# S5 branch: state and output matmuls accumulate all split products in single-bank PSUM tiles, with direct evacuation

A Trainium2 kernel in Tile, reviewed for correctness before it was run.

## The reference

~~~python
import math
import jax, jax.numpy as jnp
from jax import lax
import numpy as np
D_MODEL = 1024
BATCH = 1
SEQ = 1024
DEPTH = 1
D_MIX = D_MODEL
SSM_WIDTH = D_MIX // 2
SSM_GROUP = 16
SSM_GROUPS = SSM_WIDTH // SSM_GROUP
SSM_STATE = 64
MLA_HEADS = 4
QK_NOPE = 128
QK_ROPE = 64
QK_DIM = QK_NOPE + QK_ROPE
V_HEAD = 128
MLA_WIDTH = MLA_HEADS * V_HEAD
Q_LORA = 256
KV_LORA = 128
PLE_DIM = 256
ROPE_THETA = 10000.0
Q_BLOCK = 128
LN_EPS = 1e-5
RMS_EPS = 1e-6
DT_MIN = 1e-3
DT_MAX = 1e-1
MAX_POS_OFFSET = 4096
DEEPNORM_ALPHA = (2 * DEPTH) ** 0.25
DEEPNORM_BETA = (8 * DEPTH) ** -0.25
IN_SPLITS = (SSM_WIDTH, SSM_WIDTH, Q_LORA, KV_LORA, QK_ROPE, MLA_WIDTH)
D_IN = sum(IN_SPLITS)
IN_SPLIT_POINTS = tuple(int(v) for v in np.cumsum(IN_SPLITS)[:-1])
kernel_name = "hymba_s5_mla_deepnorm_ple"
def layer_norm(x, g, b):
    xf = x.astype(jnp.float32)
    mu = jnp.mean(xf, axis=-1, keepdims=True)
    var = jnp.mean(jnp.square(xf - mu), axis=-1, keepdims=True)
    return ((xf - mu) * lax.rsqrt(var + LN_EPS)).astype(x.dtype) * g + b
def rms_norm(x, g):
    xf = x.astype(jnp.float32)
    return (xf * lax.rsqrt(jnp.mean(xf * xf, axis=-1, keepdims=True) + RMS_EPS)).astype(x.dtype) * g
def rope_tables(positions):
    inv_freq = 1.0 / (ROPE_THETA ** (jnp.arange(0, QK_ROPE, 2, dtype=jnp.float32) / QK_ROPE))
    ang = positions.astype(jnp.float32)[..., None] * inv_freq
    return jnp.cos(ang), jnp.sin(ang)
def rotary(x, cos, sin):
    xf = x.astype(jnp.float32)
    x1, x2 = jnp.split(xf, 2, axis=-1)
    return jnp.concatenate([x1 * cos - x2 * sin, x2 * cos + x1 * sin], axis=-1).astype(x.dtype)
def s5_branch(u, a_re, a_im, log_dt, b_re, b_im, c_re, c_im, d_skip, w_glu, b_glu):
    bsz, seqlen, _ = u.shape
    f32 = jnp.float32
    uf = u.astype(f32)
    ug = uf.reshape(bsz, seqlen, SSM_GROUPS, SSM_GROUP)
    a_re = a_re.astype(f32)
    a_im = a_im.astype(f32)
    dt = jnp.exp(log_dt.astype(f32))[:, None]
    mag = jnp.exp(dt * a_re)
    ab_re = mag * jnp.cos(dt * a_im)
    ab_im = mag * jnp.sin(dt * a_im)
    den = a_re * a_re + a_im * a_im
    nr = ab_re - 1.0
    k_re = (nr * a_re + ab_im * a_im) / den
    k_im = (ab_im * a_re - nr * a_im) / den
    bu_re = jnp.einsum('gpc,blgc->lbgp', b_re.astype(f32), ug)
    bu_im = jnp.einsum('gpc,blgc->lbgp', b_im.astype(f32), ug)
    x_re = k_re * bu_re - k_im * bu_im
    x_im = k_re * bu_im + k_im * bu_re
    a_seq_re = jnp.broadcast_to(ab_re, (seqlen, 1, SSM_GROUPS, SSM_STATE))
    a_seq_im = jnp.broadcast_to(ab_im, (seqlen, 1, SSM_GROUPS, SSM_STATE))
    def combine(left, right):
        al_re, al_im, bl_re, bl_im = left
        ar_re, ar_im, br_re, br_im = right
        return (al_re * ar_re - al_im * ar_im,
                al_re * ar_im + al_im * ar_re,
                ar_re * bl_re - ar_im * bl_im + br_re,
                ar_re * bl_im + ar_im * bl_re + br_im)
    _, _, h_re, h_im = lax.associative_scan(combine, (a_seq_re, a_seq_im, x_re, x_im), axis=0)
    y = (jnp.einsum('gcp,lbgp->blgc', c_re.astype(f32), h_re)
         - jnp.einsum('gcp,lbgp->blgc', c_im.astype(f32), h_im))
    y = y.reshape(bsz, seqlen, SSM_WIDTH) + d_skip.astype(f32) * uf
    y = jax.nn.gelu(y)
    y = y * jax.nn.sigmoid(y @ w_glu.astype(f32) + b_glu.astype(f32))
    return y.astype(u.dtype)
def mla_branch(cq, ckv, kr, cos, sin, q_norm_g, w_uq, kv_norm_g, w_ukv):
    bsz, seqlen, _ = cq.shape
    q = (rms_norm(cq, q_norm_g) @ w_uq).reshape(bsz, seqlen, MLA_HEADS, QK_DIM)
    q = jnp.concatenate([q[..., :QK_NOPE],
                         rotary(q[..., QK_NOPE:], cos[:, :, None, :], sin[:, :, None, :])], axis=-1)
    kv = (rms_norm(ckv, kv_norm_g) @ w_ukv).reshape(bsz, seqlen, MLA_HEADS, QK_NOPE + V_HEAD)
    k_nope, v = kv[..., :QK_NOPE], kv[..., QK_NOPE:]
    k_rope = rotary(kr, cos, sin)
    k = jnp.concatenate([k_nope, jnp.broadcast_to(k_rope[:, :, None, :],
                                                  (bsz, seqlen, MLA_HEADS, QK_ROPE))], axis=-1)
    scale = QK_DIM ** -0.5
    n_blocks = seqlen // Q_BLOCK
    q_blocks = q.reshape(bsz, n_blocks, Q_BLOCK, MLA_HEADS, QK_DIM).transpose(1, 0, 2, 3, 4)
    key_pos = jnp.arange(seqlen)
    def attend(args):
        qb, start = args
        s = jnp.einsum('bqhd,bkhd->bhqk', qb, k, preferred_element_type=jnp.float32) * scale
        q_pos = start + jnp.arange(Q_BLOCK)
        causal = key_pos[None, :] <= q_pos[:, None]
        s = jnp.where(causal, s, -jnp.inf)
        pr = jax.nn.softmax(s, axis=-1).astype(v.dtype)
        return jnp.einsum('bhqk,bkhd->bqhd', pr, v)
    out = lax.map(attend, (q_blocks, jnp.arange(n_blocks) * Q_BLOCK))
    return out.transpose(1, 0, 2, 3, 4).reshape(bsz, seqlen, MLA_WIDTH)
def setup_inputs(seed: int = 0) -> dict:
    key = jax.random.key(seed)
    ks = jax.random.split(key, 26)
    f32 = jnp.float32
    nrm = lambda k, shape, s: jax.random.normal(k, shape, f32) * s
    x = jax.random.normal(ks[0], (BATCH, SEQ, D_MODEL), f32)
    p = jax.random.normal(ks[1], (DEPTH, BATCH, SEQ, PLE_DIM), f32)
    offsets = jax.random.randint(ks[2], (BATCH, 1), 0, MAX_POS_OFFSET, dtype=jnp.int32)
    positions = (jnp.arange(SEQ, dtype=jnp.int32)[None, :] + offsets).astype(jnp.int32)
    ln_emb_g = 1.0 + nrm(ks[3], (D_MODEL,), 0.05)
    ln_emb_b = nrm(ks[4], (D_MODEL,), 0.02)
    w_in = nrm(ks[5], (DEPTH, D_MODEL, D_IN), D_MODEL ** -0.5)
    a_re = -0.5 * jnp.exp(nrm(ks[6], (DEPTH, SSM_GROUPS, SSM_STATE), 0.05))
    a_im = math.pi * jnp.arange(SSM_STATE, dtype=f32) + nrm(ks[7], (DEPTH, SSM_GROUPS, SSM_STATE), 0.05)
    log_dt = jax.random.uniform(ks[8], (DEPTH, SSM_GROUPS), f32, math.log(DT_MIN), math.log(DT_MAX))
    b_re = nrm(ks[9], (DEPTH, SSM_GROUPS, SSM_STATE, SSM_GROUP), (2 * SSM_GROUP) ** -0.5)
    b_im = nrm(ks[10], (DEPTH, SSM_GROUPS, SSM_STATE, SSM_GROUP), (2 * SSM_GROUP) ** -0.5)
    c_re = nrm(ks[11], (DEPTH, SSM_GROUPS, SSM_GROUP, SSM_STATE), SSM_STATE ** -0.5)
    c_im = nrm(ks[12], (DEPTH, SSM_GROUPS, SSM_GROUP, SSM_STATE), SSM_STATE ** -0.5)
    d_skip = nrm(ks[13], (DEPTH, SSM_WIDTH), 1.0)
    w_glu = nrm(ks[14], (DEPTH, SSM_WIDTH, SSM_WIDTH), SSM_WIDTH ** -0.5)
    b_glu = nrm(ks[15], (DEPTH, SSM_WIDTH), 0.02)
    q_norm_g = 1.0 + nrm(ks[16], (DEPTH, Q_LORA), 0.05)
    w_uq = nrm(ks[17], (DEPTH, Q_LORA, MLA_HEADS * QK_DIM), Q_LORA ** -0.5)
    kv_norm_g = 1.0 + nrm(ks[18], (DEPTH, KV_LORA), 0.05)
    w_ukv = nrm(ks[19], (DEPTH, KV_LORA, MLA_HEADS * (QK_NOPE + V_HEAD)), KV_LORA ** -0.5)
    w_out = nrm(ks[20], (DEPTH, D_MIX, D_MODEL), D_MIX ** -0.5 * DEEPNORM_BETA)
    w_pg = nrm(ks[21], (DEPTH, D_MODEL, D_MODEL), D_MODEL ** -0.5)
    w_pp = nrm(ks[22], (DEPTH, PLE_DIM, D_MODEL), PLE_DIM ** -0.5 * DEEPNORM_BETA)
    ln_g = 1.0 + nrm(ks[23], (DEPTH, D_MODEL), 0.05)
    ln_b = nrm(ks[24], (DEPTH, D_MODEL), 0.02)
    return {"x": x, "p": p, "positions": positions, "ln_emb_g": ln_emb_g, "ln_emb_b": ln_emb_b,
            "w_in": w_in, "a_re": a_re, "a_im": a_im, "log_dt": log_dt,
            "b_re": b_re, "b_im": b_im, "c_re": c_re, "c_im": c_im, "d_skip": d_skip,
            "w_glu": w_glu, "b_glu": b_glu, "q_norm_g": q_norm_g, "w_uq": w_uq,
            "kv_norm_g": kv_norm_g, "w_ukv": w_ukv, "w_out": w_out, "w_pg": w_pg,
            "w_pp": w_pp, "ln_g": ln_g, "ln_b": ln_b}
def reference(x, p, positions, ln_emb_g, ln_emb_b, w_in, a_re, a_im, log_dt,
              b_re, b_im, c_re, c_im, d_skip, w_glu, b_glu, q_norm_g, w_uq,
              kv_norm_g, w_ukv, w_out, w_pg, w_pp, ln_g, ln_b):
    x = layer_norm(x, ln_emb_g, ln_emb_b)
    cos, sin = rope_tables(positions)
    for i in range(DEPTH):
        z = x @ w_in[i]
        xs, gs, cq, ckv, kr, gm = jnp.split(z, IN_SPLIT_POINTS, axis=-1)
        ys = s5_branch(xs, a_re[i], a_im[i], log_dt[i], b_re[i], b_im[i], c_re[i], c_im[i],
                       d_skip[i], w_glu[i], b_glu[i]) * jax.nn.silu(gs)
        ym = mla_branch(cq, ckv, kr, cos, sin, q_norm_g[i], w_uq[i], kv_norm_g[i],
                        w_ukv[i]) * jax.nn.silu(gm)
        mix = jnp.concatenate([ys, ym], axis=-1) @ w_out[i]
        u = DEEPNORM_ALPHA * x + mix
        ple = jax.nn.sigmoid(u @ w_pg[i]) * (p[i] @ w_pp[i])
        x = layer_norm(u + ple, ln_g[i], ln_b[i])
    return x
_drawn_inputs = setup_inputs
def setup_inputs(seed=0):
    import zlib
    import numpy as np
    out = dict(_drawn_inputs(seed))
    spreads = {}
    factors = {'ln_emb_b': 2.891,
     'a_re': 64.0,
     'a_im': 64.0,
     'log_dt': 64.0,
     'b_re': 64.0,
     'b_im': 64.0,
     'c_re': 64.0,
     'c_im': 64.0,
     'b_glu': 200.0,
     'q_norm_g': 8.0,
     'kv_norm_g': 8.0,
     'ln_b': 2.849,
     'w_glu': 4.799}
    for name, (base, spread) in spreads.items():
        noise = np.random.default_rng([zlib.crc32(name.encode()), seed]).standard_normal(out[name].shape)
        drawn = base * np.exp(spread * noise) if base else spread * noise
        out[name] = __import__('jax').numpy.asarray(drawn.astype(out[name].dtype))
    for name, factor in factors.items():
        out[name] = (out[name] * factor).astype(out[name].dtype)
    return out
~~~

## The kernel before

This version passed the check below.

Parts that the change does not touch are left out, as marked.

~~~python
import math
from contextlib import ExitStack
import numpy as np
import concourse.bass as bass
import concourse.tile as tile
from concourse import mybir
from concourse._compat import with_exitstack
F32 = mybir.dt.float32
F32R = mybir.dt.float32r
I32 = mybir.dt.int32
AF = mybir.ActivationFunctionType
ALU = mybir.AluOpType
AX = mybir.AxisListType
PSUM = bass.MemoryType.PSUM
DRAM = bass.MemoryType.DRAM
P = 128
S = 1024
D = 1024
NK = D // P
H = 4
G = 32
CT = 8
NCH = S // CT
LN_EPS = 1e-5
RMS_EPS = 1e-6
ALPHA = 2.0 ** 0.25
SCALE = 192.0 ** -0.5
MASK = -1e30
MAGIC = 12582912.0
NU = 40
NHF = 12
# ... lines 32 to 39 left out
TWO_PI = _cw_parts(2 * math.pi, 9, 4)
LN2 = _cw_parts(math.log(2.0), 12, 2)
PI_LO = float(np.nextafter(np.float32(math.pi), np.float32(0)))
STEPS = {"gm": 0, "lat": 8, "gs": 16, "at": 24}
# ... lines 44 to 50 left out
LAT = [
# ... lines 52 to 56 left out
GLU = [
# ... lines 58 to 63 left out
SHIFT = [(S5, -350), (LAT, -750), (GLU, -1250)]
# ... lines 65 to 71 left out
class Plan:
    HOP = 0.2
    URGENT = 0.5
    COLD = 7.0
    BIAS = {"V": 0.5, "A": 0.0, "G": 0.0, "T": 0.0, "S": 0.0}
    def __init__(self, tc):
# ... lines 78 to 82 left out
        self.shift = 0
        self.urgent = False
        self.behind = ()
        self.real = {"V": nc.vector, "A": nc.scalar, "G": nc.gpsimd, "T": nc.tensor, "S": nc.sync}
        self.vector, self.scalar, self.gpsimd, self.tensor, self.sync, self.either = (
            _Engine(self, n) for n in ("V", "A", "G", "T", "S", "VG")
        )
        self.av = _Engine(self, "AV")
    def copy(self, engines, out, in_):
        kw = {"out": out, "in_": in_}
# ... lines 93 to 125 left out
    def record(self, ways, args=()):
# ... lines 127 to 143 left out
        }
        for aps, w in ((ins, False), (outs, True)):
            for ap in aps:
                name = ap.tensor.name
# ... lines 148 to 197 left out
    def shares(eng, method, out, ins):
        if eng == "G":
            return bool(ins)
        if eng != "V":
            return False
        sb = sum(x.space != PSUM for x in ins)
        if method in ("tensor_tensor", "tensor_tensor_scan", "scalar_tensor_tensor"):
# ... lines 205 to 336 left out
def trunk(ctx, tc, I, out):
    plan = Plan(tc)
    V, A, Gp, T, SY = plan.vector, plan.scalar, plan.gpsimd, plan.tensor, plan.sync
    VG, AV = plan.either, plan.av
    up = ctx.enter_context(tc.tile_pool(name="u", bufs=NU))
    hp = ctx.enter_context(tc.tile_pool(name="h", bufs=NHF))
    cp = ctx.enter_context(tc.tile_pool(name="c", bufs=1))
    sp = ctx.enter_context(tc.tile_pool(name="sm", bufs=2))
    psA = ctx.enter_context(tc.tile_pool(name="psA", bufs=2, space=PSUM))
    psB = ctx.enter_context(tc.tile_pool(name="psB", bufs=4, space=PSUM))
    dr = ctx.enter_context(tc.tile_pool(name="dr", bufs=1, space=DRAM))
# ... lines 348 to 351 left out
    def U(name, dt=F32, shape=(P, 1024)):
        return plan.own(up.tile(list(shape), dt, name=nm(name), tag="u"), "u", NU)
    def Hf(name, dt=F32, shape=(P, 512)):
        return plan.own(hp.tile(list(shape), dt, name=nm(name), tag="h"), "h", NHF)
    def C(name, shape, dt=F32):
        return cp.tile(list(shape), dt, name=nm(name), tag=nm(name))
    def SM(name, shape, dt=F32, bufs=2):
        return plan.own(sp.tile(list(shape), dt, name=nm(name), tag=name, bufs=bufs), "sm_" + name, bufs)
    def PA(name, shape=(P, 1024), dt=F32):
        return plan.own(psA.tile(list(shape), dt, name=nm(name), tag="A"), "A", 2)
    def PB(name, shape=(P, 512), dt=F32):
        return plan.own(psB.tile(list(shape), dt, name=nm(name), tag="B"), "B", 4)
# ... lines 364 to 373 left out
    def stt(o, a, s, b, op0, op1):
        V.scalar_tensor_tensor(out=o, in0=a, scalar=s, in1=b, op0=op0, op1=op1)
    def act(o, a, fn, scale=1.0, bias=None, accum=None):
        kw = {}
        if bias is not None:
# ... lines 379 to 381 left out
        A.activation(out=o, in_=a, func=fn, scale=scale, **kw)
    def cpy(e, o, a):
        plan.copy(e._name, o, a)
    def split(hi, lo, src, eh=AV, el=None):
        cpy(eh, hi, src)
        sub(lo, src, f(hi), el or (V if src.space == PSUM else VG))
    def mm(ps, a, b, st, sp_):
        T.matmul(ps, a, b, start=st, stop=sp_)
    def mm3(ps, ah, al, bh, bl, st, sp_):
        mm(ps, ah, bh, st, False)
        mm(ps, ah, bl, False, False)
        mm(ps, al, bh, False, sp_)
    def rsqrt(o, v, shape):
        i = SM("rs_i%d" % shape[-1], shape, I32, bufs=4)
# ... lines 396 to 418 left out
    def sincos(sn, cs, r, shape):
        ab = Hf("sc_a", shape=shape)
        stt(ab, r, -1.0, r, ALU.mult, ALU.max)
        ts(ab, ab, -1.0, ALU.mult, math.pi / 2, ALU.add)
        act(sn, r, AF.Sin)
        act(cs, ab, AF.Sin)
    def pexp(o, x, shape):
        z = SM("pe_z", shape, bufs=1)
# ... lines 427 to 456 left out
    d_xln = dr.tile([NK, P, S], F32, name="d_xln")
    d_pp = dr.tile([8, P, D], F32, name="d_pp")
    d_u = dr.tile([4, CT, P, NCH], F32, name="d_u")
    d_y = dr.tile([4, CT, P, NCH], F32, name="d_y")
    d_k = dr.tile([4, 15, 16, P], F32, name="d_k")
    d_gm = dr.tile([4, P, S], F32, name="d_gm")
    d_gs = dr.tile([4, P, CT, NCH], F32, name="d_gs")
# ... lines 464 to 468 left out
    def w_split(m):
        r = wq[m]
        h, l = U("wh", F32R, (P, NK, P)), U("wl", F32R, (P, NK, P))
        split(h, l, r)
        wq[m] = (h, l)
    wf, wqr, wuv = [], [], []
    def fold():
# ... lines 476 to 495 left out
        for k in range(2):
            ps = PA("fold", (P, H, 2, P))
            for h in range(H):
                s = slice(k * P, k * P + P)
                for x in (qh, ql):
                    mm(ps[:, h].rearrange("p a l -> p (a l)"), x[:, h, s], ks[:, h].rearrange("p a l -> p (a l)"), x is qh, x is ql)
            t = Hf("fold", shape=(P, H, P))
            cpy(A, t, ps[:, :, 1])
            add(t, t, ps[:, :, 0])
            act(wf[0][:, :, k], t, AF.Copy, scale=qg[:, k : k + 1])
            stt(wf[1][:, :, k], t, qg[:, k : k + 1], f(wf[0][:, :, k]), ALU.mult, ALU.subtract)
    wpt = [(U("pr"), U("ph", F32R), U("pl", F32R)) for _ in range(2)]
# ... lines 508 to 516 left out
    def pp_tile(t, c):
        if c == 0:
            ppo[t] = U("ppo")
        ps = PB("pp")
        s, r = slice(t * P, t * P + P), slice(c * 512, c * 512 + 512)
        for k in range(2):
            mm3(ps, ppt[k][1][:, s], ppt[k][2][:, s], wpt[k][1][:, r], wpt[k][2][:, r], k == 0, k == 1)
        cpy(A, ppo[t][:, r], ps)
        if c == 1:
            SY.dma_start(out=d_pp[t], in_=ppo[t])
# ... lines 527 to 533 left out
    def ln_norm(hf):
        plan.urgent = True
        w = (P, 4)
        mv = SM("mv4", (P, 4, 2))
# ... lines 538 to 546 left out
        for j in range(4):
            x = xn[hf * 4 + j]
            plan.affine("AV", x, x, r[:, j : j + 1], b[:, j : j + 1])
        plan.urgent = False
    def ln_half(hf):
        plan.urgent = True
        for k in range(NK):
            if hf == 0:
                xh[k], xl[k] = U("xh", F32R), U("xl", F32R)
            ps = PB("xt")
            for j in range(4):
                T.transpose(ps[:, j * P : j * P + P], xn[hf * 4 + j][:, k * P : k * P + P], ident)
            s = slice(hf * 512, hf * 512 + 512)
            t = Hf("xt")
            plan.affine("AV", t, ps, lneg[:, k : k + 1], lneb[:, k : k + 1])
            split(xh[k][:, s], xl[k][:, s], t)
            SY.dma_start(out=d_xln[k][:, s], in_=t)
        plan.urgent = False
    cos = C("cos", (P, 8, 32))
    sin = C("sin", (P, 8, 32))
# ... lines 567 to 578 left out
    def proj(m, hf):
        h, l = wq[m]
        ps = PB("z")
        s = slice(hf * 512, hf * 512 + 512)
        for k in range(NK):
            mm3(ps, h[:, k], l[:, k], xh[k][:, s], xl[k][:, s], k == 0, k == NK - 1)
        return ps
    def perm(ap):
        return ap.rearrange("p (n j) -> p j n", j=CT)
    xsT = {}
    def xs_tile(m, hf):
        ps = proj(m, hf)
        if hf == 0:
            xsT[m] = U("xs", shape=(P, CT, NCH))
        cpy(A, xsT[m][:, :, hf * 64 : hf * 64 + 64], perm(ps)[:, ::-1])
        if hf == 1:
            SY.dma_start(out=d_u[m].rearrange("i p n -> p i n"), in_=xsT[m])
    gs = {}
    def gs_tile(m, hf):
        ps = proj(4 + m, hf)
        if hf == 0:
            gs[m] = U("gs", shape=(P, CT, NCH))
        act(gs[m][:, :, hf * 64 : hf * 64 + 64], perm(ps), AF.Silu)
        if hf == 1:
            SY.dma_start(out=d_gs[m], in_=gs[m])
    gmt = {}
    def gm_tile(m, hf):
        ps = proj(8 + m, hf)
        if hf == 0:
            gmt[m] = U("gm")
        act(gmt[m][:, hf * 512 : hf * 512 + 512], ps, AF.Silu)
        if hf == 1:
            SY.dma_start(out=d_gm[m], in_=gmt[m])
    wt = []
    def wt_load():
        for k in range(4):
            r = U("wtr", shape=(P, 2, 448))
            SY.dma_start(out=r, in_=I["w_tm"][k])
            wt.append(r)
    def wt_split(k):
        h, l = U("wth", F32R, (P, 2, 448)), U("wtl", F32R, (P, 2, 448))
        split(h, l, wt[k])
        wt[k] = (h, l)
    Z = {}
    ssq = C("ssq", (P, 2, 8))
    def lat_tile(t):
        ps = PB("zl", (P, 448))
        s = slice(t * P, t * P + P)
        for k in range(NK):
            h, l = wt[k // 2]
            mm3(ps, xh[k][:, s], xl[k][:, s], h[:, k % 2], l[:, k % 2], k == 0, k == NK - 1)
        if t % 2 == 0:
            Z[t // 2, "p"] = U("Z", shape=(P, 2, 448))
        z = Z[t] = Z[t // 2, "p"][:, t % 2]
        cpy(A, z, ps)
        junk = Hf("junk", shape=(P, 256))
        act(junk, z[:, 0:256], AF.Square, accum=ssq[:, 0, t : t + 1])
        act(junk[:, 0:128], z[:, 256:384], AF.Square, accum=ssq[:, 1, t : t + 1])
    L = {}
    def lat_alloc():
        L["cq"] = [(U("cqh", F32R), U("cql", F32R)) for _ in range(2)]
        L["k"] = U("kh", F32R), U("kl", F32R)
        L["v"] = U("vh", F32R, (P, 8, P)), U("vl", F32R, (P, 8, P))
        L["kr"] = U("krh", F32R), U("krl", F32R)
        L["vn"] = U("vn", shape=(P, 8, P))
# ... lines 644 to 675 left out
    def lat_transpose(hf):
        kd = L.pop(("kd", hf))
        ss = slice(hf * 512, hf * 512 + 512)
        for k in range(2):
            ps = PB("cqt")
            for j in range(4):
                T.transpose(ps[:, j * P : j * P + P], Z[hf * 4 + j][:, k * P : k * P + P], ident)
            split(L["cq"][k][0][:, ss], L["cq"][k][1][:, ss], ps)
        ps = PB("ckt")
        for j in range(4):
            T.transpose(ps[:, j * P : j * P + P], L["vn"][:, hf * 4 + j], ident)
        split(L["k"][0][:, ss], L["k"][1][:, ss], ps)
        for c in range(2):
            ps = PB("krt", dt=F32R)
            for j in range(4):
                T.transpose(ps[:, j * P : j * P + P], kd[c][:, j].rearrange("p a b -> p (a b)"), identr)
            cpy(V, L["kr"][c][:, ss], ps)
    qr = {}
    qn = {}
    def q_rope(hf):
        qd = L["qd", hf] = [Hf("qd", F32R, (P, H, 2, 64)) for _ in range(4)]
        for j in range(4):
            t = hf * 4 + j
            ps = PB("qrp", (P, H, 64))
            for k in range(2):
                ch, cl = L["cq"][k]
                s = slice(t * P, t * P + P)
                mm3(ps, ch[:, s], cl[:, s], wqr[0][:, k], wqr[1][:, k], k == 0, k == 1)
            o = Hf("qro", shape=(P, H, 64))
            rotary(o, ps, t, H)
            split(qd[j][:, :, 0], qd[j][:, :, 1], o)
    def q_rope_t(hf):
        qd = L.pop(("qd", hf))
        for h in range(H):
            if hf == 0:
                qr[h] = U("qr", F32R)
            ps = PB("qrt", dt=F32R)
            for j in range(4):
                T.transpose(ps[:, j * P : j * P + P], qd[j][:, h].rearrange("p a b -> p (a b)"), identr)
            cpy(A if h % 2 else V, qr[h][:, hf * 512 : hf * 512 + 512], ps)
    def q_nope(h, hf):
        if hf == 0:
            qn[h] = U("qnh", F32R), U("qnl", F32R)
        ss = slice(hf * 512, hf * 512 + 512)
        ps = PB("qn")
        for k in range(2):
            ch, cl = L["cq"][k]
            mm3(ps, wf[0][:, h, k], wf[1][:, h, k], ch[:, ss], cl[:, ss], k == 0, k == 1)
        hi, lo = qn[h]
        act(hi[:, ss], ps, AF.Copy, scale=kvg)
        stt(lo[:, ss], ps, kvg, f(hi[:, ss]), ALU.mult, ALU.subtract)
    def mask_init():
# ... lines 728 to 735 left out
    def scores(h, qb):
        n = (qb + 1) * P
        q = slice(qb * P, qb * P + P)
        ps = PB("s") if n <= 512 else PA("s")
        kh, kl = L["k"]
        w = 512 if n % 512 != P else n // 2 if n > P else P
        for c in range(0, n, w):
            e = min(c + w, n)
            o = ps[:, c // w * 512 : c // w * 512 + e - c]
            mm3(o, qn[h][0][:, q], qn[h][1][:, q], kh[:, c:e], kl[:, c:e], True, False)
            mm(o, qr[h][:, q], L["kr"][0][:, c:e], False, False)
            mm(o, qr[h][:, q], L["kr"][1][:, c:e], False, True)
        p = U("p")
        mx = SM("mx", (P, 1), bufs=4)
# ... lines 750 to 757 left out
        sm = SM("rsum", (P, 1), bufs=4)
        act(p[:, :n], p[:, :n], AF.Exp, scale=SCALE, bias=mx, accum=sm)
        rc = SM("rrec", (P, 1), bufs=4)
        V.reciprocal(out=rc, in_=sm)
        ts(p[:, :n], p[:, :n], rc, ALU.mult, 1.0, ALU.mult, VG)
        return p
    def probs_t(h, j, p2):
# ... lines 765 to 768 left out
        for i, p in enumerate(p2):
            kb = 2 * j + 1 + i
            for b in range(0, kb, 4):
                e = min(b + 4, kb)
                ps = PB("pt", (P, 4, P))
                for k in range(b, e):
                    T.transpose(ps[:, k - b], p[:, k * P : k * P + P], ident)
# ... lines 776 to 778 left out
    def pv(h, j, pt):
        nk = 2 * j + 2
        ps = PB("o", (P, 256))
        vh, vl = L["v"]
        for k in range(nk):
            s = slice(P, 256) if k == nk - 1 else slice(0, 256)
            a, b = (x[:, k % 4, s] for x in pt[k // 4])
            mm3(ps[:, s], vh[:, k], vl[:, k], a, b, k == 0, k == nk - 1)
        oh, ol = Hf("oh", F32R, (P, 256)), Hf("ol", F32R, (P, 256))
        split(oh, ol, ps)
        return oh, ol
    def uv_out(h, j, o):
        if j == 0:
            ym[h] = U("ymh", F32R), U("yml", F32R)
            gmr[h] = U("gmr")
            SY.dma_start(out=gmr[h], in_=d_gm[h])
        ps = PB("uv", (P, 256))
        mm3(ps, wuv[0][:, h], wuv[1][:, h], o[0], o[1], True, True)
        s = slice(j * 256, j * 256 + 256)
        t = Hf("ymt", shape=(P, 256))
        mul(t, ps, gmr[h][:, s])
        split(ym[h][0][:, s], ym[h][1][:, s], t)
    K = {}
    def s5_params():
        W = 48
        are, aim, ldt = (load_c(n, (P, W)) for n in ("a_re", "a_im", "log_dt"))
        dt = C("dt", (P, W))
        pexp(dt, ldt, (P, W))
        ea, ang = C("ea", (P, 64)), C("eang", (P, 64))
        mul(ea[:, :W], dt, are)
        mul(ang[:, :W], dt, aim)
        for x in (ea, ang):
            V.tensor_scalar_mul(x[:, W:], x[:, G:W], 8.0)
        mg = C("mg", (P, 64))
        pexp(mg, ea, (P, 64))
        r, sn, cs = C("er", (P, 64)), C("esn", (P, 64)), C("ecs", (P, 64))
        reduce_angle(r, ang, (P, 64))
        sincos(sn, cs, r, (P, 64))
        K["rho"], K["c8"], K["s8"] = mg[:, W:], cs[:, W:], sn[:, W:]
        pr, pi = C("pr", (P, 9, G)), C("pi_", (P, 9, G))
        K["pr"], K["pi"] = pr, pi
        V.memset(pr[:, 0], 1.0)
        V.memset(pi[:, 0], 0.0)
        mul(pr[:, 1], mg[:, :G], cs[:, :G])
        mul(pi[:, 1], mg[:, :G], sn[:, :G])
        for w in (1, 2, 4):
            br, bi = (x[:, w : w + 1].to_broadcast([P, w, G]) for x in (pr, pi))
            xr, xi = pr[:, 1 : 1 + w], pi[:, 1 : 1 + w]
            orr, oi = pr[:, 1 + w : 1 + 2 * w], pi[:, 1 + w : 1 + 2 * w]
            t1, t2 = (Hf("pw", shape=(P, 4, G))[:, :w] for _ in range(2))
            mul(t1, xr, br)
            mul(t2, xi, bi)
            sub(orr, t1, t2)
            t1, t2 = (Hf("pw", shape=(P, 4, G))[:, :w] for _ in range(2))
            mul(t1, xr, bi)
            mul(t2, xi, br)
            add(oi, t1, t2)
        kr, ki, den, t, nr = (C("k", (P, G)) for _ in range(5))
        ar, ai = are[:, :G], aim[:, :G]
        mul(den, ar, ar)
        mul(t, ai, ai)
        add(den, den, t)
        V.reciprocal(out=den, in_=den)
        V.tensor_scalar_add(nr, pr[:, 1], -1.0)
        mul(kr, nr, ar)
        mul(t, pi[:, 1], ai)
        add(kr, kr, t)
        mul(kr, kr, den)
        mul(ki, pi[:, 1], ar)
        mul(t, nr, ai)
        sub(ki, ki, t)
        mul(ki, ki, den)
        sg, ng = C("sg", (P, 1)), C("ng", (P, 1))
        for x, top in ((sg, -1.0), (ng, 1.0)):
            Gp.memset(x[0:64], top)
            Gp.memset(x[64:P], -top)
        bx, by, cx, cy = (Hf("bc", shape=(P, G, 16)) for _ in range(4))
        for x, n in ((bx, "b_x"), (by, "b_y"), (cx, "c_x"), (cy, "c_y")):
            SY.dma_start(out=x, in_=I[n])
        bc = lambda v: v.unsqueeze(2).to_broadcast([P, G, 16])
        V.tensor_scalar_mul(by, by, sg)
        X, Y = Hf("X", shape=(P, G, 16)), Hf("Y", shape=(P, G, 16))
        t = Hf("xt", shape=(P, G, 16))
        mul(X, bx, bc(kr))
        mul(t, by, bc(ki))
        add(X, X, t)
        t = Hf("xt", shape=(P, G, 16))
        mul(Y, by, bc(kr))
        mul(t, bx, bc(ki))
        sub(Y, Y, t)
        CX, CY = Hf("CX", shape=(P, G, 16)), Hf("CY", shape=(P, G, 16))
        V.tensor_scalar_mul(CX, cx, ng)
        V.tensor_scalar_mul(CY, cy, -1.0)
        K.update(X=X, Y=Y, CX=CX, CY=CY)
        ch = U("cxh", F32R, (P, G, 2, 16))
        split(ch[:, :, 0], ch[:, :, 1], CX)
        K["cxs"] = ch
        ic = K["ic"] = C("ic", (P, 8, 160), F32R)
        cpy(AV, ic[:, :, 0:P], ident.unsqueeze(1).to_broadcast([P, 8, P]))
        dsk = Hf("dsk", shape=(16, G, 16))
        SY.dma_start(out=dsk, in_=I["d_skip"])
        mul(dsk, dsk, ident[0:16, 0:16].unsqueeze(1).to_broadcast([16, G, 16]))
        K["d"] = dsk
    def s5_phase(b):
        c, s = U("ec", shape=(P, 8, NCH)), U("es", shape=(P, 8, NCH))
        K["e", b] = c, s
        q = slice(b * 8, b * 8 + 8)
        V.memset(c[:, :, 0:1], 1.0)
        V.memset(s[:, :, 0:1], 0.0)
        wc, ws = K["c8"][:, q].unsqueeze(2), K["s8"][:, q].unsqueeze(2)
        n = 1
        while n < NCH:
            bc, bs = wc.to_broadcast([P, 8, n]), ws.to_broadcast([P, 8, n])
            t1, t2 = (Hf("ph", shape=(P, 8, 64))[:, :, :n] for _ in range(2))
            mul(t1, c[:, :, :n], bc)
            mul(t2, s[:, :, :n], bs)
            sub(c[:, :, n : 2 * n], t1, t2)
            mul(t1, c[:, :, :n], bs)
            mul(t2, s[:, :, :n], bc)
            add(s[:, :, n : 2 * n], t1, t2)
            n *= 2
            if n < NCH:
                wc2, ws2 = SM("w2c", (P, 8, 1)), SM("w2s", (P, 8, 1))
                t1 = SM("w2t", (P, 8, 1))
                mul(t1, ws, ws)
                mul(wc2, wc, wc)
                sub(wc2, wc2, t1)
                stt(ws2, wc, 2.0, ws, ALU.mult, ALU.mult)
                wc, ws = wc2, ws2
    M = {}
    def s5_mats(b):
        g8 = slice(b * 8, b * 8 + 8)
        pw = lambda x, m0: x[:, m0 : m0 + 8, g8].rearrange("p m g -> p g m").unsqueeze(3).to_broadcast([P, 8, CT, 16])
        bc = lambda x: x[:, g8].unsqueeze(2).to_broadcast([P, 8, CT, 16])
        def outer(x, y, m0):
            o, t = U("mo", shape=(P, 8, CT, 16)), U("mt", shape=(P, 8, CT, 16))
            mul(o, pw(K["pr"], m0), bc(x), Gp)
            mul(t, pw(K["pi"], m0), bc(y), Gp)
            add(o, o, t, Gp)
            return o
        bb = outer(K["X"], K["Y"], 0)
        bh, bl = U("bbh", F32R, (P, 8, P)), U("bbl", F32R, (P, 8, P))
        bbf = bb.rearrange("p g m c -> p g (m c)")
        split(bh, bl, bbf)
        yield
        wh, wl = U("wth", F32R, (P, 8, P)), U("wtl", F32R, (P, 8, P))
        cpy(AV, K["ic"][:, :, P:], K["cxs"][:, g8].rearrange("p g a c -> p g (a c)"))
        kt = SM("kt", (P, 2, 8, 2, 16), bufs=1)
        for g0 in (0, 3, 6):
            n = min(3, 8 - g0)
            ps = PA("wt", (P, 2, 512))
            for g in range(n):
                for a, x in enumerate((bh, bl)):
                    mm(ps[:, a, g * 160 : g * 160 + 160], x[:, g0 + g], K["ic"][:, g0 + g], True, True)
            v = ps[:, :, 0:480].rearrange("p a (g c) -> p a g c", c=160)[:, :, :n]
            for a, x in enumerate((wh, wl)):
                cpy(AV, x[:, g0 : g0 + n], v[:, a, :, 0:P])
                cpy(AV, kt[:, a, g0 : g0 + n], v[:, a, :, P:].rearrange("p g (a c) -> p g a c", a=2))
        kb = SM("kb", (P, 8, 16))
        add(kb, kt[:, 0, :, 1], kt[:, 1, :, 0], VG)
        add(kt[:, 1, :, 1], kt[:, 1, :, 1], kb, VG)
        add(kb, kt[:, 0, :, 0], kt[:, 1, :, 1], VG)
        add(kb[0:16], kb[0:16], K["d"][:, g8])
        yield
        SY.dma_start(out=d_k[b, 7:].rearrange("i c f -> (i c) f"), in_=kb.rearrange("p g c -> p (g c)"))
        tr = U("tr", shape=(P, CT, 8, 16))
        src = d_k[b].rearrange("i c f -> (i c) f")
        SY.dma_start(
            out=tr.rearrange("p j g c -> p j (g c)"),
            in_=bass.AP(tensor=src.tensor, offset=src.offset, ap=[[P, P], [16 * P, CT], [1, P]]),
        )
        vv = outer(K["CX"], K["CY"], 1)
        vh, vl = U("vvh", F32R, (P, 8, P)), U("vvl", F32R, (P, 8, P))
        split(vh, vl, vv.rearrange("p g m c -> p g (m c)"))
        th, tl = U("th", F32R, (P, 8, CT, 16)), U("tl", F32R, (P, 8, CT, 16))
        split(th, tl, tr.rearrange("p j g c -> p g j c"))
        th, tl = (x.rearrange("p g j c -> p g (j c)") for x in (th, tl))
        M[b] = dict(w=(wh, wl), v=(vh, vl), t=(th, tl))
        yield
    def s5_in(b):
        u = U("su", shape=(P, 8, NCH))
        SY.dma_start(out=u.rearrange("p g n -> p (g n)"), in_=d_u[b].rearrange("i (c g) n -> (i c) (g n)", g=8))
        M[b, "u"] = u
    def s5_usplit(b):
        u = M.pop((b, "u"))
        uu = [U("suu", F32R, (P, 4, 2, NCH)) for _ in range(2)]
        for q in range(2):
            split(uu[q][:, :, 0], uu[q][:, :, 1], u[:, q * 4 : q * 4 + 4])
        M[b]["u"] = uu
    def s5_state(b):
        re, im = Hf("re", shape=(P, 4, NCH)), Hf("im", shape=(P, 4, NCH))
        wh, wl = M[b]["w"]
        for q in range(2):
            ps = PA("w", (P, 4, 2, NCH))
            for g in range(4):
                o = ps[:, g].rearrange("p a n -> p (a n)")
                r = M[b]["u"][q][:, g].rearrange("p a n -> p (a n)")
                mm(o, wh[:, q * 4 + g], r, True, False)
                mm(o, wl[:, q * 4 + g], r, False, True)
            t = Hf("wt", shape=(P, 4, NCH))
            cpy(A, t, ps[:, :, 1])
            for par in range(2):
                for c, dst in enumerate((re, im)):
                    src = slice(64 * c, 64 * c + 64)
                    add(dst[64 * par : 64 * par + 64, 2 * q : 2 * q + 2], ps[src, par::2, 0], t[src, par::2])
        c, s = (x[:, 4 * (b % 2) : 4 * (b % 2) + 4] for x in K["e", b // 2])
        a, d, e = (Hf("rt", shape=(P, 4, NCH)) for _ in range(3))
        mul(a, re, c, VG)
        mul(d, im, s, VG)
        add(a, a, d, VG)
        mul(e, im, c, VG)
        mul(re, re, s, VG)
        sub(e, e, re, VG)
        for q in range(4):
            rho = K["rho"][:, 4 * b + q : 4 * b + q + 1].to_broadcast([P, NCH])
            for x in (a, e):
                V.tensor_tensor_scan(out=x[:, q], data0=rho, data1=x[:, q], initial=0.0, op0=ALU.mult, op1=ALU.add)
        hh = U("hh", shape=(P, 8, NCH))
        Gp.memset(hh[:, :, 0:1], 0.0)
        x1, x2, x3, x4 = (Hf("rt", shape=(P, 4, NCH)) for _ in range(4))
        mul(x1, a, c, VG)
        mul(x2, e, s, VG)
        mul(x3, a, s, VG)
        mul(x4, e, c, VG)
        n1 = NCH - 1
        for par in range(2):
            r = slice(64 * par, 64 * par + 64)
            sub(hh[0:64, par::2, 1:], x1[r, :, :n1], x2[r, :, :n1])
            add(hh[64:P, par::2, 1:], x3[r, :, :n1], x4[r, :, :n1])
        hu = [U("hu", F32R, (P, 4, 2, NCH)) for _ in range(2)]
        for q in range(2):
            split(hu[q][:, :, 0], hu[q][:, :, 1], hh[:, q * 4 : q * 4 + 4])
        M[b]["h"] = hu
    def s5_out(b):
        y = U("sy", shape=(P, 8, NCH))
        th, tl = M[b]["t"]
        vh, vl = M[b]["v"]
        for q in range(2):
            ps = PA("y", (P, 4, 2, NCH))
            for g in range(4):
                o = ps[:, g].rearrange("p a n -> p (a n)")
                r, h = (M[b][x][q][:, g].rearrange("p a n -> p (a n)") for x in ("u", "h"))
                gg = q * 4 + g
                mm(o, th[:, gg], r, True, False)
                mm(o, tl[:, gg], r, False, False)
                mm(o, vh[:, gg], h, False, False)
                mm(o, vl[:, gg], h, False, True)
            t = Hf("yt", shape=(P, 4, NCH))
            cpy(A, t, ps[:, :, 1])
            add(y[:, q * 4 : q * 4 + 4], ps[:, :, 0], t)
        act(y, y, AF.Gelu_apprx_tanh)
        SY.dma_start(out=d_y[b].rearrange("j (c g) n -> (j c) (g n)", g=8), in_=y.rearrange("p g n -> p (g n)"))
        del M[b]
        M[b, "out"] = True
    Y = {}
    ysT = {}
    def glu_w():
        Y["b"] = load_c("b_glu", (P, 4))
        for k in range(0, 4, 2):
            w = U("wg", shape=(P, 2, 512))
            SY.dma_start(out=w, in_=I["w_glu"][k : k + 2].rearrange("k p c -> p k c"))
            h, l = U("wgh", F32R, (P, 2, 512)), U("wgl", F32R, (P, 2, 512))
            split(h, l, w)
            for i in range(2):
                Y["w", k + i] = h[:, i], l[:, i]
    def glu_y(k):
        assert (k, "out") in M
        y = U("yT")
        SY.dma_start(out=y.rearrange("p (j n) -> p j n", j=CT), in_=d_y[k].rearrange("j p n -> p j n"))
        h, l = U("yTh", F32R), U("yTl", F32R)
        split(h, l, y)
        Y[k] = y, h, l
    def glu_gs(m):
        g = Y["gs", m] = U("gsr", shape=(P, CT, NCH))
        SY.dma_start(out=g, in_=d_gs[m])
    def glu(m, hf):
        if hf == 0:
            ysT[m] = U("ysh", F32R), U("ysl", F32R)
        ps = PB("glu")
        s = slice(hf * 512, hf * 512 + 512)
        for k in range(4):
            wh, wl = Y["w", k]
            ms = slice(m * P, m * P + P)
            mm3(ps, wh[:, ms], wl[:, ms], Y[k][1][:, s], Y[k][2][:, s], k == 0, k == 3)
        sg = Hf("sg")
        act(sg, ps, AF.Sigmoid, bias=Y["b"][:, m : m + 1])
        mul(sg, sg, Y[m][0][:, s])
        sg = sg.rearrange("p (j n) -> p j n", j=4)
        j4 = slice(hf * 4, hf * 4 + 4)
        mul(sg, sg, Y["gs", m][:, j4])
        split(perm(ysT[m][0])[:, j4], perm(ysT[m][1])[:, j4], sg)
    uT = {}
    wo = {}
    def wo_load(m):
        r = U("wor", shape=(P, NK, P))
        SY.dma_start(out=r, in_=I["w_out"][m])
        x = U("xr")
        SY.dma_start(out=x, in_=d_xln[m])
        wo[m] = r, x
    def wo_split(m):
        r, x = wo[m]
        h, l = U("woh", F32R, (P, NK, P)), U("wol", F32R, (P, NK, P))
        split(h, l, r)
        wo[m] = h, l, x
    def out_proj(m, hf):
        h, l, x = wo[m]
        s = slice(hf * 512, hf * 512 + 512)
        ps = PB("op")
        for k in range(NK):
            ch, cl = (ysT[k] if k < 4 else ym[k - 4])
            mm3(ps, h[:, k], l[:, k], ch[:, s], cl[:, s], k == 0, k == NK - 1)
        if hf == 0:
            uT[m] = U("uh", F32R), U("ul", F32R)
        stt(x[:, s], x[:, s], ALPHA, ps, ALU.mult, ALU.add)
        split(uT[m][0][:, s], uT[m][1][:, s], x[:, s])
    wp = {}
    fin = {}
    vt = {}
    def wp_load(c, k):
        r = U("wpr", shape=(P, 2, 512))
        SY.dma_start(out=r, in_=I["w_pg"][c, :, 2 * k : 2 * k + 2])
        wp[c, k] = r
    def wp_split(c, k):
        r = wp[c, k]
        h, l = U("wph", F32R, (P, 2, 512)), U("wpl", F32R, (P, 2, 512))
        split(h, l, r)
        wp[c, k] = h, l
    def fin_load():
        fin["g"], fin["b"] = U("lng"), U("lnb")
        SY.dma_start(out=fin["g"], in_=I["ln_g"])
        SY.dma_start(out=fin["b"], in_=I["ln_b"])
    def emb_load(t):
        vt[t] = U("ppr")
        SY.dma_start(out=vt[t], in_=d_pp[t])
    def gate(t, c):
        s = slice(t * P, t * P + P)
        cs = slice(c * 512, c * 512 + 512)
        pu = [PB("ut", dt=F32R) for _ in range(2)]
        for i in range(2):
            for k in range(4):
                T.transpose(pu[i][:, k * P : k * P + P], uT[4 * c + k][i][:, s], identr)
        u = Hf("utok")
        cpy(A, u, f(pu[0]))
        add(u, u, f(pu[1]))
        v = vt[t]
        if c == 0:
            fin["st", t] = C("bnf", (P, 3, 6))
        last = t == 7 and c == 1
        parts = 2 if last else 1
        w = 512 // parts
        for i in range(parts):
            ps = PA("g", (P, 512)) if t % 2 else PB("g")
            for k in range(NK):
                wh, wl = (x[:, k % 2, i * w : i * w + w] for x in wp[c, k // 2])
                mm3(ps[:, 0:w], uT[k][0][:, s], uT[k][1][:, s], wh, wl, k == 0, k == NK - 1)
            if last:
                plan.urgent = True
            sg = Hf("sgg")
            act(sg[:, 0:w], ps[:, 0:w], AF.Sigmoid)
            cs = slice(c * 512 + i * w, c * 512 + i * w + w)
            e = V if t > 5 and c else VG
            mul(sg[:, 0:w], sg[:, 0:w], v[:, cs], e)
            add(v[:, cs], sg[:, 0:w], u[:, i * w : i * w + w], e)
            V.bn_stats(out=fin["st", t][:, c + i], in_=v[:, cs])
            plan.urgent = False
    def final(t):
        v = vt[t]
        mv = SM("mv", (P, 2))
        V.bn_aggr(out=mv, in_=fin["st", t][:, 0 : 3 if t == 7 else 2])
        ve = SM("ve", (P, 1))
        V.tensor_scalar_add(ve, mv[:, 1:2], LN_EPS)
        r = SM("rstd", (P, 1))
        rsqrt(r, ve, (P, 1))
        if t < 7:
            b = SM("nmr", (P, 1))
            stt(b, mv[:, 0:1], -1.0, r, ALU.mult, ALU.mult)
            for c in range(2):
                cs = slice(c * 512, c * 512 + 512)
                act(v[:, cs], v[:, cs], AF.Identity, scale=r, bias=b)
                mul(v[:, cs], v[:, cs], fin["g"][:, cs], VG)
                add(v[:, cs], v[:, cs], fin["b"][:, cs], V if t == 6 and c else VG)
                if t == 6:
                    SY.dma_start(out=out[t * P : t * P + P, cs], in_=v[:, cs])
            if t < 6:
                SY.dma_start(out=out[t * P : t * P + P], in_=v)
            return
        for c in range(2):
            cs = slice(c * 512, c * 512 + 512)
            stt(v[:, cs], v[:, cs], mv[:, 0:1], fin["g"][:, cs], ALU.subtract, ALU.mult)
        for c in range(2):
            cs = slice(c * 512, c * 512 + 512)
            stt(v[:, cs], v[:, cs], r, fin["b"][:, cs], ALU.mult, ALU.add)
            SY.dma_start(out=out[t * P : t * P + P, cs], in_=v[:, cs])
    def warm():
        z = U("z", F32R)
        V.memset(f(z)[:, 0:512], 0.0)
        ps = PB("warm")
        for _ in range(8):
            mm(ps, z[:, 0:P], z[:, 0:512], True, True)
    warm()
    for k in range(2):
        pp_load(wpt, "w_pp", k, 0)
        pp_load(ppt, "p_t", k, 0)
    for k in range(2):
        pp_load(wpt, "w_pp", k, 1)
    for t in range(4):
        ln_load(t)
    for k in range(2):
        pp_load(ppt, "p_t", k, 1)
    for t in range(4, 8):
        ln_load(t)
    lneg = load_c("ln_emb_g", (P, NK))
    lneb = load_c("ln_emb_b", (P, NK))
    for m in range(2):
        w_load(m)
    qg = load_c("q_norm_g", (P, 2))
    kvg = load_c("kv_norm_g", (P, 1))
    for k in range(2):
        pp_split(wpt, k, 0)
        pp_split(ppt, k, 0)
    for k in range(2):
# ... lines 1200 to 1367 left out
def kernel(**inputs):
    import concourse.bacc as _bacc
    from concourse.bass_utils import run_bass_kernel_spmd as _run
    nc = _bacc.Bacc("TRN2", target_bir_lowering=False, num_devices=1)
    arrays, aps = {}, {}
    for name, v in _layout(inputs).items():
        arrays[f"in_{name}"] = v
        aps[name] = nc.dram_tensor(f"in_{name}", v.shape, mybir.dt.from_np(v.dtype), kind="ExternalInput").ap()
    out = nc.dram_tensor("out_0", (S, D), F32, kind="ExternalOutput").ap()
# ... lines 1377 to 1381 left out
~~~

## The change

The S5 state and output products used to keep the high and low halves of the moving operand in separate PSUM columns, spread over a two-bank tile, and add them afterwards. The change lets the PE do that addition with the three-product `mm3` form used elsewhere in the kernel, so each half of the groups fits one bank from the `B` pool. This removes the `wt` and `yt` staging tiles and their adds. The state evacuation becomes plain copies on either ScalarE or VectorE, and the GELU reads PSUM directly.

~~~diff
--- before.py
+++ after.py
@@ -968,20 +968,16 @@
     def s5_state(b):
         re, im = Hf("re", shape=(P, 4, NCH)), Hf("im", shape=(P, 4, NCH))
         wh, wl = M[b]["w"]
         for q in range(2):
-            ps = PA("w", (P, 4, 2, NCH))
+            ps = PB("w", (P, 4, NCH))
             for g in range(4):
-                o = ps[:, g].rearrange("p a n -> p (a n)")
-                r = M[b]["u"][q][:, g].rearrange("p a n -> p (a n)")
-                mm(o, wh[:, q * 4 + g], r, True, False)
-                mm(o, wl[:, q * 4 + g], r, False, True)
-            t = Hf("wt", shape=(P, 4, NCH))
-            cpy(A, t, ps[:, :, 1])
+                r = M[b]["u"][q][:, g]
+                mm3(ps[:, g], wh[:, q * 4 + g], wl[:, q * 4 + g], r[:, 0], r[:, 1], True, True)
             for par in range(2):
                 for c, dst in enumerate((re, im)):
                     src = slice(64 * c, 64 * c + 64)
-                    add(dst[64 * par : 64 * par + 64, 2 * q : 2 * q + 2], ps[src, par::2, 0], t[src, par::2])
+                    cpy(AV, dst[64 * par : 64 * par + 64, 2 * q : 2 * q + 2], ps[src, par::2])
         c, s = (x[:, 4 * (b % 2) : 4 * (b % 2) + 4] for x in K["e", b // 2])
         a, d, e = (Hf("rt", shape=(P, 4, NCH)) for _ in range(3))
         mul(a, re, c, VG)
         mul(d, im, s, VG)
@@ -1013,21 +1009,15 @@
         y = U("sy", shape=(P, 8, NCH))
         th, tl = M[b]["t"]
         vh, vl = M[b]["v"]
         for q in range(2):
-            ps = PA("y", (P, 4, 2, NCH))
+            ps = PB("y", (P, 4, NCH))
             for g in range(4):
-                o = ps[:, g].rearrange("p a n -> p (a n)")
-                r, h = (M[b][x][q][:, g].rearrange("p a n -> p (a n)") for x in ("u", "h"))
+                u, h = (M[b][x][q][:, g] for x in ("u", "h"))
                 gg = q * 4 + g
-                mm(o, th[:, gg], r, True, False)
-                mm(o, tl[:, gg], r, False, False)
-                mm(o, vh[:, gg], h, False, False)
-                mm(o, vl[:, gg], h, False, True)
-            t = Hf("yt", shape=(P, 4, NCH))
-            cpy(A, t, ps[:, :, 1])
-            add(y[:, q * 4 : q * 4 + 4], ps[:, :, 0], t)
-        act(y, y, AF.Gelu_apprx_tanh)
+                mm3(ps[:, g], th[:, gg], tl[:, gg], u[:, 0], u[:, 1], True, False)
+                mm3(ps[:, g], vh[:, gg], vl[:, gg], h[:, 0], h[:, 1], False, True)
+            act(y[:, q * 4 : q * 4 + 4], ps, AF.Gelu_apprx_tanh)
         SY.dma_start(out=d_y[b].rearrange("j (c g) n -> (j c) (g n)", g=8), in_=y.rearrange("p g n -> p (g n)"))
         del M[b]
         M[b, "out"] = True
     Y = {}
~~~

## The check

The check is the build for the chip, then a run in the instruction-level simulator with its race detector on. The run must end, and the outputs must be finite and agree with the reference within bounds. The ways it can end:

A. it passes
B. a data race: two accesses to the same memory (SBUF, PSUM or DRAM) that nothing orders, a PSUM bank conflict among them
C. a semaphore race: a wait that different increments can meet, or an increment or clear that is not ordered with a wait and can change what the wait sees
D. deadlock or hang: instructions wait on each other for ever, whether the build finds the cycle, the simulator stops, or the run times out
E. NaN or inf turns up in an output or on the way
F. wrong values: finite, but they differ from the reference by more than the check allows
G. a read of memory that was never written or still holds another tile's data, or an access out of bounds
H. the build refuses the kernel: no space, an operand or instruction that the hardware rules do not allow, or a check of the builder such as low-precision accumulation
I. the chip stops the program with an error

## The review, before the run

**Accumulation flags within one bank (least trusted place).** `PB("w", (P, 4, NCH))` holds 4 × 128 fp32 = 512 columns, exactly one 2 KiB bank, so all four groups share a zero region. The Trainium skill's page "PSUM — Partial Sum Buffer" says a starting matmul clears the written bits of the whole bank on its quadrants, but not the data.
- In `s5_state`, each group runs start, accumulate, accumulate before the next group starts. Group g+1 clears bits that group g no longer needs.
- In `s5_out`, the first `mm3(..., True, False)` starts and the second `mm3(..., False, True)` only accumulates. That is six matmuls with one start per group.
- Trouble would need group g+1's start to move ahead of group g's `al` product, for instance while `wl` or the low half is still pending. The scheduler's dependencies go by PSUM bank within a tensor, which keeps these in code order.
- The old code had the same exposure: two 256-column groups per bank, with `wl` after `wh`. `fold` still does the same thing with `ps[:, h]`.

**Two engines reading one bank.** The four `cpy(AV, dst[...], ps[src, par::2])` calls have no data dependency between them and may split across ScalarE and VectorE. Same-bank accesses are serialized per tensor. `s5_mats` already issues unordered `cpy(AV, ...)` reads of `wh` and `kt` data from the same banks of one tile.

**Slots.** Pool `B` has 4 slots of one bank and pool `A` has 2 of two banks, 8 banks in all, unchanged.
- `s5_state` and `s5_out` each need only one `B` tile live at a time in code order. The peak elsewhere is `gate`, with two `ut` tiles.
- Every visible `PB` tile is consumed inside the function that takes it. Since first writes follow issue order per tag, the earliest pending instruction can likely proceed.
- Hoisting S5 by `SHIFT` may now make it wait behind attention's `B` tiles, which costs time and does not form a cycle.
- `Hf` pressure falls by one tile in each function.

**Shapes.** `uu[q]` and `hu[q]` are `(P, 4, 2, NCH)`, so `[:, g]` is `(P, 2, 128)`, and `[:, 0]` and `[:, 1]` are the high and low `(P, 128)` parts. The weights `wh[:, q*4+g]`, `th[:, gg]` and `vh[:, gg]` are `(P, 128)`, and the output `ps[:, g]` is `(P, 128)`. F32R matmuls with 128 columns already occur in `scores` at `n = 128` and in `pv`.

**Coverage.** `ps[src, par::2]` is `(64, 2, 128)` and matches `dst[64*par:..., 2*q:2*q+2]`. Over `q`, `par` and `c`, all of `re` and `im` are written, with the same index mapping as the removed adds. Both halves of `y` are written by the GELU before the `d_y` DMA.

**Partition shift.** The copies move partitions 0–63 to 64–127 and back. The old VectorE add made the same shift, and the output/input starts of 0 and 64 are ordinary quadrant starts. ScalarE may now do it too, for which the visible code shows no precedent, so a small build risk remains.

**Leftover names.** Nothing after the removed lines reads `t` in either function. `c` is reassigned by `c, s = ...` as before.

**Numerics.** Only the low × low product is dropped, as in every other `mm3`. With `log_dt` scaled by 64 it lies between about -442 and -147, so `dt` underflows to zero. The recurrent input is then zero, and the branch is essentially `d_skip * u`. The missing term is second order in the split residual and negligible there. GELU from fp32 PSUM sees the same values as GELU from the fp32 `y` tile.

**Engine access.** PE writes PSUM, and ScalarE and VectorE read it. No GpSimd or DMA operand touches PSUM: `AV` excludes GpSimd, and the `VG` operations read only SBUF tiles.

Chances: A 89%, B 2%, C 0.5%, D 2.5%, E 0.5%, F 2.5%, G 0.5%, H 2%, I 0.5%.

Forecast: A.

## The result

The version passed the check.

## An earlier try

An earlier version of this change was refused by the build:

~~~text
AssertionError: Matmult output 0 (w322_371): the access pattern [[512, 128], [0, 2], [1, 128]] ([step, count] pairs, steps in elements) names some elements more than once. No semaphore wait can go between two writes of one instruction, and bass does not define which of them stays (an accumulating DMA loses additions). Name each element once, or split the instruction into several, each waiting for the one before to complete.
  line 1373, in kernel: trunk(tc, aps, out)
  line 1323, in trunk: plan.issue()
  line 335, in issue: getattr(self.real[ran[i]], method)(*ops[i]["args"], **kw)
~~~

From that version to this one:

~~~diff
--- before.py
+++ after.py
@@ -381,20 +381,18 @@
             kw["accum_out"] = accum
         A.activation(out=o, in_=a, func=fn, scale=scale, **kw)
     def cpy(e, o, a):
         plan.copy(e._name, o, a)
     def split(hi, lo, src, eh=AV, el=None):
         cpy(eh, hi, src)
         sub(lo, src, f(hi), el or (V if src.space == PSUM else VG))
     def mm(ps, a, b, st, sp_):
         T.matmul(ps, a, b, start=st, stop=sp_)
-    def twice(ps):
-        return ps.unsqueeze(1).to_broadcast([P, 2, NCH])
     def mm3(ps, ah, al, bh, bl, st, sp_):
         mm(ps, ah, bh, st, False)
         mm(ps, ah, bl, False, False)
         mm(ps, al, bh, False, sp_)
     def rsqrt(o, v, shape):
         i = SM("rs_i%d" % shape[-1], shape, I32, bufs=4)
         V.tensor_single_scalar(out=i, in_=v.bitcast(I32), scalar=1, op=ALU.logical_shift_right)
         ts(i, i, -1.0, ALU.mult, 1597463007.0, ALU.add)
         V.tensor_scalar_mul(v, v, -0.5)
@@ -968,20 +966,19 @@
             split(uu[q][:, :, 0], uu[q][:, :, 1], u[:, q * 4 : q * 4 + 4])
         M[b]["u"] = uu
     def s5_state(b):
         re, im = Hf("re", shape=(P, 4, NCH)), Hf("im", shape=(P, 4, NCH))
         wh, wl = M[b]["w"]
         for q in range(2):
             ps = PB("w", (P, 4, NCH))
             for g in range(4):
                 r = M[b]["u"][q][:, g]
-                mm(ps[:, g], wl[:, q * 4 + g], r[:, 0], True, False)
-                mm(twice(ps[:, g]), wh[:, q * 4 + g], r, False, True)
+                mm3(ps[:, g], wh[:, q * 4 + g], wl[:, q * 4 + g], r[:, 0], r[:, 1], True, True)
             for par in range(2):
                 for c, dst in enumerate((re, im)):
                     src = slice(64 * c, 64 * c + 64)
                     cpy(AV, dst[64 * par : 64 * par + 64, 2 * q : 2 * q + 2], ps[src, par::2])
         c, s = (x[:, 4 * (b % 2) : 4 * (b % 2) + 4] for x in K["e", b // 2])
         a, d, e = (Hf("rt", shape=(P, 4, NCH)) for _ in range(3))
         mul(a, re, c, VG)
         mul(d, im, s, VG)
         add(a, a, d, VG)
@@ -1011,22 +1008,20 @@
     def s5_out(b):
         y = U("sy", shape=(P, 8, NCH))
         th, tl = M[b]["t"]
         vh, vl = M[b]["v"]
         for q in range(2):
             ps = PB("y", (P, 4, NCH))
             for g in range(4):
                 u, h = (M[b][x][q][:, g] for x in ("u", "h"))
                 gg = q * 4 + g
-                mm(ps[:, g], tl[:, gg], u[:, 0], True, False)
-                mm(twice(ps[:, g]), th[:, gg], u, False, False)
-                mm(ps[:, g], vl[:, gg], h[:, 0], False, False)
-                mm(twice(ps[:, g]), vh[:, gg], h, False, True)
+                mm3(ps[:, g], th[:, gg], tl[:, gg], u[:, 0], u[:, 1], True, False)
+                mm3(ps[:, g], vh[:, gg], vl[:, gg], h[:, 0], h[:, 1], False, True)
             act(y[:, q * 4 : q * 4 + 4], ps, AF.Gelu_apprx_tanh)
         SY.dma_start(out=d_y[b].rearrange("j (c g) n -> (j c) (g n)", g=8), in_=y.rearrange("p g n -> p (g n)"))
         del M[b]
         M[b, "out"] = True
     Y = {}
     ysT = {}
     def glu_w():
         Y["b"] = load_c("b_glu", (P, 4))
         for k in range(0, 4, 2):
~~~

## Which parts matter

Each of these was run through the same check:

- the change without its part at lines 972 to 979 (from `ps = PA("w", (P, 4, 2, NCH))`) of the kernel before: was refused by the build ("AssertionError: tensor_copy free size mismatch: AP[0] has 256 elements per partition, AP[1] has 512 elements per partition /   line 1372, in kernel: trunk(tc, aps, out) /   line 1322, in trunk: plan.issue()")
- the change without its part at lines 1017 to 1029 (from `ps = PA("y", (P, 4, 2, NCH))`) of the kernel before: passed the check

## Why

**What the runs fix.** The full change passed. The change without its `s5_out` part also passed, so the new `s5_state` passes the check with the old output code too.

The change without lines 972 to 979 was refused, with 256 against 512 elements per partition. That version kept `ps = PA("w", (P, 4, 2, NCH))` but had the new copy. There `ps[src, par::2]` is 2 × 2 × 128 = 512 per partition, and the destination `2 * q : 2 * q + 2` is 2 × 128 = 256. The narrower tile and the plain copy must therefore change together.

**One element, one write per instruction.** The earlier try wanted the `ah·bh` and `ah·bl` products summed by a single matmul, with `twice(ps[:, g])` as output. Its pattern `[[512, 128], [0, 2], [1, 128]]` names each column twice, and the builder refused it. The passing version issues `ah·bh`, `ah·bl` and `al·bh` as separate matmuls, each naming 128 distinct columns. The skill page on TensorE says matmuls start and complete in program order, so each later product meets a finished partial sum.

**Written bits in the shared bank.** `(P, 4, NCH)` is 4 × 128 = 512 fp32 columns, one bank. As the review recalls, a starting matmul clears the bits of the whole bank on its quadrants and leaves the data.
- In `s5_state` each group is complete after its one `mm3(..., True, True)`. The next group's start clears bits that nobody needs, and the finished sums stay.
- In `s5_out` the calls end `True, False` and then `False, True`: six products, one start.

Two small slips would break this; neither was run.
- On the chip, with `True` on the second `mm3`, the output would hold only the `vh`/`vl` products.
- With a loop doing all four `u` sums before the four `h` sums, group 3's start would on the chip clear the bits of groups 0 to 2. On the chip, their first `h` products would then overwrite.

**Reads and reuse of the bank.** Four `cpy(AV, ...)` calls in `s5_state`, or one `act` in `s5_out`, read the tile after its matmuls. Accesses to one bank of one tile are serialized, and the race detector found nothing. Each function has one `B` tile per trip of `q`, fully consumed before the next one in code order. The pool keeps four slots, and both runs that built also ended.

**Coverage.** Each stationary slice is (128, 128), so all 128 output partitions are written. Over `q`, `par` and `c` the copies fill `re` and `im`, with the index map of the removed adds. The GELU writes `y[:, q * 4 : q * 4 + 4]` for both `q` before the `d_y` DMA.

**Numerics.** The old code also formed the low × low product; `mm3` drops it, as elsewhere in the kernel. The outputs stayed within bounds.

**What stays open.** The check is weak for the state path. `log_dt` is scaled by 64 and lies between about -442 and -147, so in the reference `dt` underflows to 0. Then `ab_re` is 1, `ab_im` is 0, both `k` factors are 0, and the state stays zero. Before the GELU, `y` reduces to the `d_skip` term, so a value error in `re`, `im` or the `h` products could hide.

Which engine ran each copy is also not shown, so the pass does not prove that ScalarE accepts the 0 to 64 partition shift. The planner's ordering code is left out above; what is shown for it is the passing runs.

## On a chip

Two engines on one bank and quadrant at once raise an error on the chip, reads against reads included, by the skill page "PSUM — Partial Sum Buffer". The race detector covers the ordering of the `cpy(AV, ...)` reads, but no chip run is shown. Nothing shown says how closely the chip's F32R products match the simulator's.

## The review in hindsight

The forecast of A was right. The deciding step was the flag trace: "each group runs start, accumulate, accumulate before the next group starts", and for the output "six matmuls with one start per group". With the column count of one bank, that answered the place the review trusted least. The coverage line also matches the run that kept the old tile and failed on 512 against 256 elements.

There are two real flaws. "Every visible `PB` tile is consumed inside the function that takes it" is not exact: `proj` returns its `ps` to the caller, and `warm` never reads its own. Neither affects the slot argument for the changed functions.

The review also used the underflow of `dt` only to call the dropped product negligible. The same fact means the check hardly tests the values in `s5_state`, which it did not say.

## What to carry to other kernels

When several accumulation groups share a PSUM bank, list every start flag in issue order and confirm that each group is finished before the next start; the data survives the clear, but the written bits do not. Do not fold two products into one matmul by repeating output elements with a step of 0: the builder refuses it, so issue separate accumulating matmuls. When a PSUM tile loses a dimension, change every reader in the same edit: here a copy whose element count did not match was refused, but a mismatch that keeps the count need not be caught that way. Ask also whether the check's inputs make the changed path carry nonzero values.
